# A change to a kernel

A Trainium2 kernel in raw Bass. Each change is traced through the code before it is run; then its result is given, and at the end why.

## The inputs

From the reference program:

~~~python
D_MODEL = 1024
BATCH = 1
SEQ = 512
DEPTH = 2
DEC_BATCH = 8
DEC_SEQ = 4
PAST_LEN = 2048
PAGE_SIZE = 128
N_GLA = (DEPTH + 1) // 2
N_MLA = DEPTH // 2
ALPHA = (2.0 * DEPTH) ** 0.25
BETA = (8.0 * DEPTH) ** -0.25
LN_EPS = 1e-5
RMS_EPS = 1e-6
NEG_INF = -1e30
GLA_HEADS = 4
GLA_DK = D_MODEL // 2 // GLA_HEADS
GLA_DV = D_MODEL // GLA_HEADS
GLA_GATE_RANK = 16
GLA_TAU = 16.0
GLA_CHUNK = 64
GLA_IN = 2 * GLA_HEADS * GLA_DK + 2 * GLA_HEADS * GLA_DV + GLA_GATE_RANK
MLA_HEADS = D_MODEL // 128
MLA_D_NOPE = 128
MLA_D_ROPE = 64
MLA_D_V = 128
MLA_Q_LORA = 3 * D_MODEL // 4
MLA_KV_LORA = D_MODEL // 4
MLA_IN = MLA_Q_LORA + MLA_KV_LORA + MLA_D_ROPE
ROPE_THETA = 10000.0
Q_BLOCK = 128
PEER_HEADS = 8
PEER_N_KEYS = 128
PEER_N_EXPERTS = PEER_N_KEYS ** 2
PEER_TOPK = 16
PEER_D_QUERY = 256
PEER_BLOCK = 128
kernel_name = 'hybrid_gla_mla_peer_step'
~~~

The reference program's inputs, by name, type and shape:

~~~text
x_prompt: float32 [1, 512, 1024]
x_sample: float32 [8, 4, 1024]
c_prompt: float32 [1, 1024]
c_sample: float32 [8, 1024]
cache_ckv: float32 [1, 160, 128, 256]
cache_krope: float32 [1, 160, 128, 64]
state_gla: float32 [1, 8, 4, 128, 256]
page_table: int32 [8, 16]
ada_w: float32 [2, 1024, 6144]
ada_b: float32 [2, 6144]
ln_g: float32 [2, 2, 1024]
ln_b: float32 [2, 2, 1024]
gla_w_in: float32 [1, 1024, 3088]
gla_w_g2: float32 [1, 16, 512]
gla_b_g: float32 [1, 512]
gla_norm_g: float32 [1, 256]
gla_w_o: float32 [1, 1024, 1024]
mla_w_in: float32 [1, 1024, 1088]
mla_g_q: float32 [1, 768]
mla_g_kv: float32 [1, 256]
mla_w_uq: float32 [1, 768, 1536]
mla_w_uk: float32 [1, 256, 8, 128]
mla_w_uv: float32 [1, 256, 8, 128]
mla_w_o: float32 [1, 1024, 1024]
peer_w_q: float32 [2, 1024, 2048]
peer_k1: float32 [2, 128, 128]
peer_k2: float32 [2, 128, 128]
peer_u: float32 [2, 16384, 1024]
peer_v: float32 [2, 16384, 1024]
~~~

## The kernel

This version passes the check below. Parts that the changes do not touch are left out, as marked.

~~~python
import numpy as np
import concourse.bass as bass
from concourse import mybir
from contextlib import ExitStack
F32 = mybir.dt.float32
F32R = mybir.dt.float32r
I32 = mybir.dt.int32
U32 = mybir.dt.uint32
ALU = mybir.AluOpType
ACT = mybir.ActivationFunctionType
AX = mybir.AxisListType.X
P = 128
D = 1024
KC = D // P
SEQ, DEC_B, DEC_T, PAST, PAGE = 512, 8, 4, 2048, 128
NS_TOK = DEC_B * DEC_T
N = SEQ + NS_TOK
HALF = N // 2
TILES = [(i, P) for i in range(SEQ // P)] + [(SEQ // P, NS_TOK)]
NT = len(TILES)
NSEQ = 1 + DEC_B
ALPHA = 4.0 ** 0.25
LN_EPS, RMS_EPS, NEG = 1e-5, 1e-6, -1e30
GH, GDK, GDV, GCH, GTAU = 4, 128, 256, 64, 16.0
# ... lines 25 to 28 left out
PH, NK, TOPK = 8, 128, 16
TROWS, TCOLS = 4, 4
TCAND = TROWS * TOPK + (TOPK - TROWS) * TCOLS
RING = 8
SLOT = 1024
TPG = 4
NBLK = N // 32
# ... lines 36 to 39 left out
PICK = 3
ND = PICK * P
ROWS = TPG + 1
SPREAD = P // NS_TOK
DBLK = ND // 32
STREAM = 32
HEAD_TURNS, CLOSE_TURNS, IN_BUFS, OUT_BUFS = 70, 20, 2, 3
# ... lines 47 to 49 left out
    at, out = 0, {}
# ... lines 51 to 63 left out
    ps, js = p[:NS_TOK], j[:, :NS_TOK]
# ... lines 65 to 87 left out
        self.eng, self.sem, self.n = eng, sem, 0
# ... lines 89 to 98 left out
        self.sem, self.base = sem, base
# ... lines 100 to 103 left out
        self.buf, self.landed, self.used = buf, landed, used
        self.loaded = self.taken = 0
    def load(self, sp, src):
        n = self.loaded
        if n >= RING:
            sp.wait_ge(self.used, n - RING + 1)
        sp.dma_start(self.buf[:, n % RING, 0:src.shape[-1]], src).then_inc(self.landed[n % RING], 16)
        self.loaded = n + 1
    def load_loop(self, sp, srcs, first, count):
        base = self.loaded
# ... lines 114 to 123 left out
        self.taken = n + 1
        return self.buf[:, n % RING, :]
class Arena:
    def __init__(self, buf, width):
        self.buf, self.width, self.at = buf, width, 0
    def __call__(self, *shape, at=None):
        n = int(np.prod(shape))
        if at is not None:
            self.at = at
        a = self.buf[:, self.at:self.at + n]
        self.at += n
        assert self.at <= self.width, (self.at, self.width)
        if len(shape) == 2:
            a = a.rearrange("p (a b) -> p a b", b=shape[1])
        elif len(shape) == 3:
            a = a.rearrange("p (a b c) -> p a b c", b=shape[1], c=shape[2])
        elif len(shape) == 4:
            a = a.rearrange("p (a b c d) -> p a b c d", b=shape[1], c=shape[2], d=shape[3])
        return a
def cols(tile, np_):
    return slice(tile * P, tile * P + np_)
def build(nc, d):
    ctx = ExitStack()
    with ctx:
        sb = lambda name, w, dt=F32: ctx.enter_context(nc.sbuf_tensor(name, [P, w], dt))
        sem = lambda name: ctx.enter_context(nc.semaphore(name))
# ... lines 150 to 153 left out
        def mark(name, per_use):
            handle, base = shared.get(name, (None, 0))
            handle = handle or sem(name)
            shared[name] = (handle, base + per_use)
            return Mark(handle, base)
        ring_buf = sb("ring", RING * SLOT)[:, :].rearrange("p (s c) -> p s c", c=SLOT)
# ... lines 160 to 162 left out
        modT = sb("modT", 2 * 4 * KC * NSEQ)[:, :].rearrange("p (l w k s) -> p l w k s", l=2, w=4, s=NSEQ)
        lay, ncon = const_layout()
        con = sb("con", ncon)
        arena_w, pick_exp_w = 34360, 11100
# ... lines 167 to 171 left out
        arena_buf = sb("arena", arena_w)
        ps = ctx.enter_context(nc.psum_tensor("ps", [P, 8, 512], F32))
# ... lines 174 to 181 left out
        K = {name: con[:, a:a + n] for name, (a, n) in lay.items()}
        ident = K["ident"]
        ring = Ring(ring_buf, [sem(f"slot{i}_landed") for i in range(RING)], sem("slots_used"))
        used = ring.used
        con_in, x_in, stage_over = sem("con_in"), sem("x_in"), sem("stage_over")
        dve_chain = Steps(nc.vector, sem("dve_step"))
        stages, plan = [], [0]
        def reserve(n):
            plan[0] += n
            return plan[0] - n
        def transpose(pe, out, in_):
            return pe.transpose(out, in_, ident[0:in_.shape[0], 0:in_.shape[0]])
# ... lines 194 to 229 left out
        class RowsOfU:
# ... lines 231 to 274 left out
            def steps(self, e, a, b):
                for n in range(a, b):
                    self.step(e, n)
# ... lines 278 to 282 left out
            def turn(self, e, a, b):
                for n in range(a, b):
                    got, out = self.buffers(n)
                    e.wait_ge(*self.landed[n % IN_BUFS](16 * (n // IN_BUFS + 1)))
                    if n >= OUT_BUFS:
                        self.here(e, n - OUT_BUFS)
                    e.transpose(out.rearrange("p (b k r) -> p k b r", b=4, k=KC),
                                got.rearrange("p (k b r) -> p k b r", b=4, k=KC)).then_inc(self.turned.sem, 1)
# ... lines 291 to 299 left out
            def copy_on_act(self, e, n, h):
# ... lines 301 to 305 left out
                e.activation(o, ps[:, 3 + h, :].rearrange("p (k a r) -> p k a r", k=4, a=4), ACT.Copy).then_inc(self.copied.sem, 1)
        def pair(b):
            return ps[:, b:b + 2, 0:HALF]
        def halves(a):
# ... lines 310 to 315 stand in the diff
                k = CGROUPS * step + j
                mm = pe.matmul(ps[rows_of_cgroup(j), bank, :], cond[:, k], slot_of(k)[:, h * 512:(h + 1) * 512],
                               start=(step == 0), stop=(step == KSTEPS - 1), skip_group_check=True)
                if last_use:
                    mm.then_inc(used, 1)
# ... lines 321 to 331 stand in the diff
            colT_ps, colT_done = mark("u_turn_ps", 1).sem, mark("u_turned", 2).sem
            parts_done, rows_ps = mark("q_var__ada_parts", G6), mark("qT_ps__ada_rows_ps", G6)
# ... lines 334 to 350 left out
            def pe(e):
# ... lines 352 to 360 left out
                for n in range(G6):
# ... lines 362 to 368 left out
                    if n:
                        fold(n - 1)
# ... lines 371 to 377 stand in the diff
                mm.then_inc(colT_ps, 1)
            def dve(e):
                e.memset(cond, 0.0).then_inc(cond_ready, 1)
                e.wait_ge(bias_in, 16)
                def row_out(n):
                    e.wait_ge(*rows_ps(n + 1))
                    o = slice(n * D, (n + 1) * D)
                    b = 4 + 2 * (n % 2)
                    e.tensor_tensor(rows[0:NSEQ, o], ps[0:NSEQ, b:b + 2, :].rearrange("p a b -> p (a b)"),
                                    bias[0:NSEQ, o], ALU.add).then_inc(row_done, 1)
                for n in range(G6):
                    e.wait_ge(used, base + RING * (n + 1))
                    if n >= 2:
                        e.wait_ge(*rows_ps(n - 1))
                    b = 2 * (n % 2)
                    e.tensor_copy(parts[:, n % 2], ps[:, b:b + 2, :].rearrange("p a b -> p (a b)")).then_inc(parts_done.sem, 1)
# ... lines 394 to 407 stand in the diff
            xT_ps, hT_done, tmp_done = mark("xT_ps", KC + 1), mark("hT_done", KC), mark("hT_tmp", 2)
# ... lines 409 to 427 left out
            def dve(e):
# ... lines 429 to 432 left out
                e.wait_ge(*tmp_done(1))
# ... lines 434 to 452 stand in the diff
            def sp(e):
# ... lines 454 to 463 left out
            def pe(e):
                if w_o is not None:
                    for g in range(2):
                        def bank_free(t):
                            if g and t >= 3:
# ... lines 469 to 486 stand in the diff
                    [DEC_B, DEC_T, D])).then_inc(rows_in.sem, 16)
                r = 2 * l + which
                e.dma_start(lng, d["ln_g"][r:r + 1, :].broadcast_to([P, D])).then_inc(rows_in.sem, 16)
# ... lines 490 to 496 left out
            def dve(e):
# ... lines 498 to 513 stand in the diff
                def statistics(t, np_):
                    r, one = slice(0, np_), slice(t, t + 1)
                    for g in range(2):
                        ins = e.bn_stats(st[r, t, g], x[r, t, g * 512:(g + 1) * 512])
                    D_(ins)
                    D_(e.bn_aggr(mv[r, t], st[r, t].rearrange("p a b -> p (a b)")))
                    e.tensor_scalar(rstd[r, one], mv[r, t, 1:2], LN_EPS, None, ALU.add).then_inc(var_ready.sem, 1)
# ... lines 521 to 549 left out
        def stage_gla(turner):
# ... lines 551 to 569 left out
            normg = A(GDV)
# ... lines 571 to 577 stand in the diff
            first = lambda name, n: mark(name, n).sem
            g_ps, lsp_done, g_done = first("g_ps__dot_done", NT), first("lsp_done__coef_ready", NT), first("g_done__acc_done", NT)
            B_ps, B_done, D_done, exp_done, kd_done = first("B_ps__dots_gelu", NT), sem("B_done"), sem("D_done"), sem("exp_done"), sem("kd_done")
            vr_done, ket_ps, ket_done = sem("vr_done"), first("ket_ps__v_hi", NT), first("ket_done__u_lo", NT)
            att_ps, att_done, ds_ps, ds_done = first("att_ps__v_lo", NT), first("att_done", NT), sem("ds_ps"), sem("ds_done")
            o_ps = sem("o_ps")
# ... lines 584 to 589 left out
            def sp(e):
# ... lines 591 to 598 left out
                turner.steps(e, 16, 26)
# ... lines 600 to 606 stand in the diff
            def pool(e):
# ... lines 608 to 625 stand in the diff
                    slot = ring.take(e)
# ... lines 627 to 672 left out
                for t, np_ in TILES:
                    for h in range(GH):
# ... lines 675 to 680 stand in the diff
                        e.wait_ge(oT_done, t)
# ... lines 682 to 684 left out
                for t in range(4):
# ... lines 686 to 688 left out
                    for u in range(2):
# ... lines 690 to 693 left out
                        for h in range(GH):
# ... lines 695 to 700 stand in the diff
                        e.wait_ge(o_read, t)
                    for h in range(GH):
# ... lines 703 to 705 left out
                        for u in range(2):
                            n = 2 * t + u
                            if n:
                                mm = e.matmul(o[u * GCH:(u + 1) * GCH], qk[:, h, n * GCH:(n + 1) * GCH],
                                              states[:, n % 3, h * GDV:(h + 1) * GDV], start=False, stop=(u == 1), skip_group_check=True)
# ... lines 711 to 716 stand in the diff
                e.wait_ge(att_done, 5)
                e.wait_ge(qsel_done, 2)
                e.wait_ge(o_read, 4)
                for h in range(GH):
                    o = ps[0:NS_TOK, 2 + h // 2, (h % 2) * GDV:(h % 2 + 1) * GDV]
                    e.matmul(o, attT[0:NS_TOK, 0, h * P:h * P + NS_TOK], vtok[0:NS_TOK, 4, h * GDV:(h + 1) * GDV],
# ... lines 723 to 731 stand in the diff
                        e.wait_ge(ds_done, NCHUNK + max(n - 1, 0))
                        for b in (2 * q, 2 * q + 1):
                            mm = e.matmul(ps[:, 6 + n % 2, (b % 2) * GDV:(b % 2 + 1) * GDV], kem[0:NS_TOK, b, :],
                                          vtok[0:NS_TOK, 4, h * GDV:(h + 1) * GDV], start=True, stop=True)
# ... lines 736 to 741 stand in the diff
                def head_out(m):
                    e.wait_ge(used, base + m + 1)
# ... lines 744 to 766 left out
                for g in range(4):
                    for t, np_ in TILES:
# ... lines 769 to 777 stand in the diff
            def dve(e):
# ... lines 779 to 834 left out
                def statistics(t, np_):
                    o = lambda h: o_of(np_, h)
                    e.wait_ge(o_ps, t + 1 if t < 4 else 8)
                    for h in range(GH):
                        ins = e.bn_stats(st[0:np_, h], o(h))
                    S_(ins)
                    for h in range(GH):
                        ins = e.bn_aggr(mv[0:np_, h], st[0:np_, h])
                    S_(ins)
                    e.tensor_scalar(rstd[0:np_], mv[0:np_, :, 1], LN_EPS, None, ALU.add).then_inc(ovar, 1)
                def normalise(t, np_):
                    o = lambda h: o_of(np_, h)
                    e.wait_ge(ostd, t + 1)
                    S_(e.reciprocal(rstd[0:np_], rstd[0:np_]))
                    if t:
                        e.wait_ge(oT_ps, t)
                    for h in range(GH):
                        ins = e.tensor_scalar(onorm[0:np_, h * GDV:(h + 1) * GDV], o(h), mv[0:np_, h, 0:1], rstd[0:np_, h:h + 1],
                                              ALU.subtract, ALU.mult)
                    ins.then_inc(o_read, 1)
                    e.wait_ge(o_read, t + 1)
                    v = onorm[0:np_].rearrange("p (h v) -> p h v", h=GH)
                    S_(e.tensor_tensor(v, v, normg[0:np_].unsqueeze(1).broadcast_to([np_, GH, GDV]), ALU.mult))
                    e.wait_ge(vr_done, 20)
                    e.tensor_tensor(onorm[0:np_], onorm[0:np_], rtok[0:np_, t], ALU.mult).then_inc(on_done, 1)
# ... lines 860 to 868 left out
                def next_state(n):
# ... lines 870 to 872 left out
                    for h in range(GH):
# ... lines 874 to 878 left out
                        else:
# ... lines 880 to 885 stand in the diff
# ... lines 886 to 891 left out
                    else:
                        e.wait_ge(o_ps, 3)
# ... lines 894 to 899 stand in the diff
                        e.wait_ge(ds_ps, NCHUNK + 4 * h)
                    for b in range(DEC_B):
                        ins = e.tensor_scalar(kem[0:NS_TOK, b], gtok[0:NS_TOK, 4, h * P:(h + 1) * P], K["seqsel"][0:NS_TOK, b:b + 1],
# ... lines 903 to 921 stand in the diff
            here = len(stages)
# ... lines 923 to 1191 left out
        def stage_gates(l, turner):
            A = Arena(arena_buf, arena_w)
            slotT = A(3, N)
            NBLK = DBLK
# ... lines 1196 to 1238 left out
                        e.matmul(o, K["fold"], parts[:, h], start=True, stop=True).then_inc(rows_ps.sem, 1)
# ... lines 1240 to 1282 left out
                    e.dma_start(d["mod"][:, G6 * D:], rows[0:NSEQ]).then_inc(rows_io.sem, 16)
# ... lines 1284 to 1355 left out
            def sp(e):
# ... lines 1357 to 1374 left out
                if ada:
                    turner.all_here(e)
                    e.dma_start(bias[0:NSEQ], d["ada_b"][:, G6 * D:].broadcast_to([NSEQ, G6 * D])).then_inc(bias_in.sem, 16)
                    with e.Fori(1, G6) as i:
                        rows_in(i)
# ... lines 1380 to 1388 stand in the diff
            v_rows_buf = A(TPG, D)
            spread = v_rows_buf[:, 0].rearrange("p (k n) -> p k n", k=KC)
            dots, coef = A(ROWS), A(ROWS)
            flat = hT_buf[:, :]
# ... lines 1393 to 1409 stand in the diff
            def sp(e):
                def turn(i, first=False):
                    for j in range(RING):
                        n, tt = base + j, j % TPG
                        if first:
                            e.wait_ge(used, n - RING + 1)
                        else:
                            e.wait_ge(*(u_lo if j < TPG else v_lo)(i * TPG + (tt + 1 - TPG)))
                        t = i * TPG + tt
                        src = d["peer_uT"][l, bass.ds(t, 1)].rearrange("a p c -> (a p) c") if j < TPG else d["peer_v"][l][:, bass.ds(t * D, D)]
                        e.dma_start(ring_buf[:, n % RING, :], src).then_inc(ring.landed[n % RING], 16)
# ... lines 1421 to 1432 left out
            def pe(e):
                def hidden(t, tt):
# ... lines 1435 to 1437 left out
                    for k in range(KC):
                        m = slice(k * P, (k + 1) * P)
                        for n, (w, v) in enumerate(((hi, 0), (hi, 1), (lo, 0))):
# ... lines 1441 to 1464 stand in the diff
                e.wait_ge(*h_split(1))
# ... lines 1466 to 1472 left out
                def turn(i):
                    hidden(i + 1, 0)
                    hidden(i + 1, 1)
                    output(i)
                    hidden(i + 1, 2)
                    hidden(i + 1, 3)
# ... lines 1479 to 1483 left out
            def act(e):
                def hi_part(t, j):
# ... lines 1486 to 1489 left out
                    else:
                        e.activation(vR[:, tt, 0], ring_buf[:, n % RING, :], ACT.Copy).then_inc(v_hi.sem, 1)
                def gelu(t, tt):
# ... lines 1493 to 1502 stand in the diff
                def picked_gelu(c):
                    e.wait_ge(*dot_done(c * ROWS + ROWS))
                    e.activation(dots, dots, ACT.Gelu).then_inc(gelu_done.sem, 1)
                def turn(t, v, first=False, last=False, load=True):
                    e.wait_ge(*h_ps(t * TPG + 1))
                    hi_part(t, 2)
                    gelu(t, 0)
# ... lines 1510 to 1517 stand in the diff
                        hi_part(t + 1, 0)
# ... lines 1519 to 1574 left out
            def dve(e):
                def u_part(t, tt):
                    e.wait_ge(*u_hi(t * TPG + (tt + 1)))
                    e.tensor_tensor(uR[:, tt % 2, 1], ring_buf[:, (base + tt) % RING, :], uR[:, tt % 2, 0].bitcast(F32), ALU.subtract).then_inc(u_lo.sem, 1)
                def v_part(t, tt):
                    e.wait_ge(*v_hi(t * TPG + (tt + 1)))
# ... lines 1581 to 1591 stand in the diff
                        e.wait_ge(*coef_ready(c))
                    row = u_got[j]
                    e.scalar_tensor_tensor(out=row, in0=row, scalar=1.0, in1=xrow[:, j // TPG], op0=ALU.mult, op1=ALU.mult,
                                           accum_out=dots[:, j:j + 1]).then_inc(dot_done.sem, 1)
# ... lines 1596 to 1599 left out
                def accumulate(c, j):
                    e.wait_ge(*v_here[j](c * 16 + 16))
                    if j == 0:
                        e.wait_ge(*coef_ready(c + 1))
                    if not (isinstance(c, int) and c == 0 and j == 0):
                        e.wait_ge(*acc_done(c * ROWS + j))
# ... lines 1606 to 1623 stand in the diff
                    multiply(t, 0, v)
                    u_part(t, 3)
                    multiply(t, 1, v)
                def second_half(t, v, last=False, rows=True):
# ... lines 1628 to 1640 left out
                    a_lo(t, 2)
# ... lines 1642 to 1648 stand in the diff
                u_part(0, 0)
                u_part(0, 1)
                for v in range(2):
                    e.wait_ge(*xrow_ps(v + 1))
                    b = 4 + 2 * v
# ... lines 1654 to 1684 stand in the diff
                e.sem_inc(used, turns * RING)
# ... lines 1686 to 2172 left out
                e.tensor_tensor(fold_f, K["fold"].unsqueeze(1).broadcast_to(sh), back.unsqueeze(2).broadcast_to(sh), ALU.mult).then_inc(side_dve, 1)
# ... lines 2174 to 2182 left out
        def peer(l, turner):
            stages.append(stage_modulate(l, 1))
# ... lines 2185 to 2191 stand in the diff
        stages.append(stage_gla(rows0))
        stages.append(stage_close(0, 0, w_o="gla_wo", turner=rows0))
# ... lines 2194 to 2197 left out
        stages.append(stage_close(1, 0, w_o="mla_wo", turner=rows1))
# ... lines 2199 to 2244 left out
    ins = {
        "con": con, "rope_tok": rope_tok, "rope_feat": rope_feat,
        "cT": cat([a["c_prompt"], a["c_sample"]]).T.reshape(KC, P, NSEQ).transpose(1, 0, 2).reshape(P, -1),
        "ada_w": a["ada_w"].reshape(2, KC, P, 6, D).transpose(0, 3, 1, 2, 4).reshape(-1, P, D),
        "ada_b": a["ada_b"].reshape(1, -1),
        "x": cat([a["x_prompt"].reshape(SEQ, D), a["x_sample"].reshape(NS_TOK, D)]),
# ... lines 2251 to 2282 left out
    d["mod"] = nc.dram_tensor("mod_rows", (NSEQ, 12 * D), F32, kind="Internal").ap()
# ... lines 2284 to 2298 left out
~~~

## The check

Each version is built for the chip and then run in the instruction-level simulator with its race detector on. The run must end, and the outputs must be finite and agree with the reference within bounds. A version can fail by a data race, a semaphore race, a deadlock, NaN or inf, wrong values, a read of memory that it has not written, or a refusal by the build. The simulator fills memory that was never written with NaN and refuses most reads of bytes that still belong to an earlier tile.

## Change 1, to the kernel above

~~~diff
--- before.py
+++ after.py
@@ -310,6 +310,8 @@
             return a.rearrange("p (h n) -> p h n", h=2)
         CGROUPS = 4
         KSTEPS = KC // CGROUPS
+        FIRST_ROWS, LAYER_ROWS = 2, 6
+        conditioning = lambda: Arena(arena_buf, arena_w)(KC, NS_TOK, at=arena_w - KC * NS_TOK)
         rows_of_cgroup = lambda j: slice(NS_TOK * j, NS_TOK * (j + 1))
         def ada_partial(pe, bank, cond, slot_of, h, step, last_use):
             for j in range(CGROUPS):
@@ -321,11 +323,11 @@
             return mm
         def stage_ada():
             A = Arena(arena_buf, arena_w)
-            G6 = 6
+            G6 = FIRST_ROWS
             rows, bias = A(G6 * D), A(G6 * D)
             cT = A(KC, NSEQ)
-            cond = A(KC, NS_TOK)
             parts = A(2, D)
+            cond = conditioning()
             base = reserve(G6 * RING)
             c_in, bias_in, cond_ready = mark("u_turn_in0", 16).sem, mark("ada_bias_io", 32).sem, mark("u_copied", 2).sem
             row_done, rows_saved = sem("mod_row_done"), bias_in
@@ -371,7 +373,7 @@
                 fold(G6 - 1)
                 ring.taken = G6 * RING
                 e.wait_ge(row_done, G6)
-                for w, q in enumerate((0, 1, 3, 4)):
+                for w, q in enumerate((0, 1)):
                     for k in range(KC):
                         o = (w * KC + k) * NSEQ
                         mm = transpose(e, ps[:, 0, o:o + NSEQ], rows[0:NSEQ, q * D + k * P:q * D + (k + 1) * P])
@@ -394,14 +396,14 @@
                     if n:
                         row_out(n - 1)
                 row_out(G6 - 1)
-                columns_out(e, 0, 0, colT_ps, 1, colT_done)
+                columns_out(e, 0, 0, colT_ps, 1, colT_done, 0, 2)
             return sp, pe, act, dve, pool
-        def columns_out(e, l, bank, ready, n, done):
+        def columns_out(e, l, bank, ready, n, done, a=0, b=4):
             e.wait_ge(ready, n)
-            v = ps[:, bank, 0:4 * KC * NSEQ].rearrange("p (w r) -> p w r", w=4)
-            o = modT[:, l].rearrange("p w k s -> p w (k s)")
-            e.tensor_copy(o[:, 0:4:2], v[:, 0:4:2]).then_inc(done, 1)
-            e.tensor_scalar(o[:, 1:4:2], v[:, 1:4:2], 1.0, None, ALU.add).then_inc(done, 1)
+            v = ps[:, bank, 0:(b - a) * KC * NSEQ].rearrange("p (w r) -> p w r", w=b - a)
+            o = modT[:, l, a:b].rearrange("p w k s -> p w (k s)")
+            e.tensor_copy(o[:, 0:b - a:2], v[:, 0:b - a:2]).then_inc(done, 1)
+            e.tensor_scalar(o[:, 1:b - a:2], v[:, 1:b - a:2], 1.0, None, ALU.add).then_inc(done, 1)
         def stage_modulate(l, which):
             A = Arena(arena_buf, arena_w)
             tmp = A(KC, DEC_B, DEC_T)
@@ -434,19 +436,18 @@
                 o = hT[:, :, SEQ:N].rearrange("p k (s t) -> p k s t", t=DEC_T)
                 e.tensor_tensor(o, tmp, spread(shift), ALU.add).then_inc(tmp_done.sem, 1)
             return sp, pe, act, dve, lambda e: None
-        def stage_close(l, which, w_o=None, yT=None, turner=None):
+        def stage_close(l, which, w_o=None, turner=None):
             A = Arena(arena_buf, arena_w)
-            if yT is not None:
-                y_sample = A(D, at=KC * ND)
+            y_picked, y_sample = A(D), A(D)
             gate = A(2, D)
             lng, lnb = A(D), A(D)
             z = A(2, 512)
             st, mv = A(NT, 2, 6), A(NT, 2)
             rstd, shift = A(NT), A(NT)
             rows_in, z_ready, var_ready, std_ready, coef_ready, x_std, x_gained = (mark(*s) for s in (
-                ("gate_rows_in", 64), ("out_gated", 2 * NT), ("var_ready", NT), ("std_ready", NT), ("norm_coef", NT),
+                ("gate_rows_in", 64), ("out_gated", 2 * NT), ("var_ready__mod_cols_ps", NT), ("std_ready__mod_cols", NT), ("norm_coef", NT),
                 ("x_standard", NT), ("x_gained", NT)))
-            tps = mark("y_tok_ps", NT - 1) if yT is not None else None
+            folded = mark("y_sample_folded", 1) if w_o is None else None
             out_rows = RowProduct(2, reserve(8)) if w_o is not None else None
             here = len(stages)
             y0 = (l * 6 + (5 if which else 2)) * D
@@ -469,18 +470,9 @@
                                 e.wait_ge(*z_ready(t - 2))
                         out_rows.group(e, hT, lambda t: (5 * g + t) % 8, bank_free)
                 else:
-                    for t, np_ in TILES:
-                        if t == 4:
-                            e.wait_ge(*z_ready(2))
-                        if t == PICK:
-                            continue
-                        if t > PICK:
-                            for g in range(2):
-                                mm = e.matmul(ps[0:np_, 2 * (t % 4) + g, :], K["fold"], y_sample[:, g * 512:(g + 1) * 512], start=True, stop=True)
-                        else:
-                            for k in range(KC):
-                                mm = transpose(e, ps[0:np_, 2 * (t % 4) + k // 4, (k % 4) * P:(k % 4 + 1) * P], yT[:, k, cols(t, np_)])
-                        mm.then_inc(tps.sem, 1)
+                    for g in range(2):
+                        mm = e.matmul(ps[0:NS_TOK, g, :], K["fold"], y_sample[:, g * 512:(g + 1) * 512], start=True, stop=True)
+                    mm.then_inc(folded.sem, 1)
             def act(e):
                 e.dma_start(gate[:, 0], d["mod"][0:1, y0:y0 + D].broadcast_to([P, D])).then_inc(rows_in.sem, 16)
                 e.dma_start(gate[0:NS_TOK, 1], d["mod"][1:NSEQ, y0:y0 + D].unsqueeze(1).broadcast_to(
@@ -498,16 +490,20 @@
                 D_ = dve_chain
                 gated = [0]
                 def residual(t, np_, g):
+                    c = slice(g * 512, (g + 1) * 512)
                     if w_o is not None:
                         out_rows.wait(e, g, t)
-                        b = (5 * g + t) % 8
+                        y = ps[0:np_, (5 * g + t) % 8, :]
+                    elif t < PICK:
+                        y = ps[0:np_, 2 + 2 * t + g, :]
+                    elif t == PICK:
+                        y = y_picked[:, c]
                     else:
-                        e.wait_ge(*tps(t + 1 - (t >= PICK)))
-                        b = 2 * (t % 4) + g
+                        e.wait_ge(*folded(1))
+                        y = ps[0:np_, g, :]
                     i = gated[0]
                     gated[0] += 1
-                    c = slice(g * 512, (g + 1) * 512)
-                    e.tensor_tensor(z[0:np_, i % 2], ps[0:np_, b, :], gate[0:np_, t // 4, c], ALU.mult).then_inc(z_ready.sem, 1)
+                    e.tensor_tensor(z[0:np_, i % 2], y, gate[0:np_, t // 4, c], ALU.mult).then_inc(z_ready.sem, 1)
                     e.wait_ge(*z_ready(i + 1))
                     D_(e.scalar_tensor_tensor(out=x[0:np_, t, c], in0=x[0:np_, t, c], scalar=ALPHA,
                                               in1=z[0:np_, i % 2], op0=ALU.mult, op1=ALU.add))
@@ -571,7 +567,18 @@
             st, mv = A(GH, 6), A(GH, 2)
             rstd = A(GH)
             last, last_s = A(GH, NCHUNK), A(GH, DEC_B)
-            base = reserve(24)
+            MROWS = LAYER_ROWS - FIRST_ROWS
+            UNITS = 2 * MROWS
+            bias, cond = A(D), conditioning()
+            parts = tmpA
+            mod_row = lambda r: (bias if r == 0 else vtok[:, r - 1])[0:NSEQ]
+            S0_of = lambda h: S0[:, h] if h < 2 else ke.rearrange("p h n -> p (h n)")[:, 0:DEC_B * GDV] if h == 2 else \
+                gtok[:, 0:4].rearrange("p t c -> p (t c)")
+            mod_io = mark("ada_bias_io", 16 * 2 * MROWS)
+            parts_ps, parts_done = mark("score_ps__ada_parts_ps", MROWS), mark("q_var__ada_parts", UNITS)
+            rows_ps, rows_done = mark("qT_ps__ada_rows_ps", UNITS), mark("qT_done__ada_rows", UNITS)
+            colT_ps, colT_done = mark("var_ready__mod_cols_ps", 1), mark("std_ready__mod_cols", 2)
+            base = reserve(24 + RING * MROWS)
             vr = RowProduct(4, base + 8)
             small_in = sem("gla_small_in")
             qk_done, gl_ps, gl_done = sem("qk_done"), sem("gl_ps"), sem("gl_done")
@@ -600,7 +607,16 @@
                 weights(16, 20)
                 turner.steps(e, 26, 36)
                 weights(20, 24)
-                turner.steps(e, 36, HEAD_TURNS)
+                turner.steps(e, 36, 46)
+                at = 46
+                for r, n in enumerate((57, 61, 67, HEAD_TURNS)):
+                    for j in range(RING):
+                        if r == 0 and j == 4:
+                            turner.steps(e, at, 52)
+                            at = 52
+                        ring.load(e, d["ada_w"][(FIRST_ROWS + r) * RING + j])
+                    turner.steps(e, at, n)
+                    at = n
                 turner.flush(e, HEAD_TURNS)
                 for t, np_ in TILES:
                     e.dma_start(x[0:np_, t, :], d["x"][t * P:t * P + np_, :]).then_inc(x_in, 16)
@@ -608,18 +624,38 @@
                 e.dma_start(wgl, d["gla_wgl"]).then_inc(small_in, 16)
                 e.dma_start(wg2[0:17], d["gla_wg2"]).then_inc(small_in, 16)
                 e.dma_start(normg, d["gla_norm_g"].broadcast_to([P, GDV])).then_inc(small_in, 16)
-                for h in range(2):
-                    e.dma_start(S0[:, h].rearrange("p (b v) -> p b v", b=DEC_B), d["state_gla"][:, h].rearrange("b k v -> k b v")).then_inc(S0_in[h], 16)
+                def state_in(h):
+                    e.dma_start(S0_of(h).rearrange("p (b v) -> p b v", b=DEC_B), d["state_gla"][:, h].rearrange("b k v -> k b v")).then_inc(S0_in[h % 2], 16)
+                def bias_in(r):
+                    q = (FIRST_ROWS + r) * D
+                    e.dma_start(mod_row(r), d["ada_b"][:, q:q + D].broadcast_to([NSEQ, D])).then_inc(mod_io.sem, 16)
+                def row_out(r):
+                    q = (FIRST_ROWS + r) * D
+                    e.wait_ge(*rows_done(2 * r + 2))
+                    e.dma_start(d["mod"][:, q:q + D], mod_row(r)).then_inc(mod_io.sem, 16)
+                state_in(0)
+                state_in(1)
+                bias_in(0)
+                e.wait_ge(ket_ps, NT)
+                state_in(2)
+                for r in range(1, MROWS):
+                    e.wait_ge(o_ps, r)
+                    e.wait_ge(*mod_io(16 * r))
+                    bias_in(r)
                 e.wait_ge(ds_done, NCHUNK)
+                state_in(3)
                 e.dma_start(d["o_gla_p"].rearrange("h k v -> k h v"),
                             states[:, NCHUNK % 3].rearrange("p (h v) -> p h v", h=GH)).then_inc(sp_out, 16)
                 for h in range(GH):
                     e.wait_ge(ds_done, NCHUNK + 4 * (h + 1))
-                    v = S0[:, h % 2].rearrange("p (b v) -> p b v", b=DEC_B)
+                    v = S0_of(h).rearrange("p (b v) -> p b v", b=DEC_B)
                     e.dma_start(d["o_gla_s"][:, h].rearrange("b k v -> k b v"), v).then_inc(s_out[h % 2], 16)
-                    e.wait_ge(s_out[h % 2], 16 * (h // 2 + 1))
-                    if h + 2 < GH:
-                        e.dma_start(v, d["state_gla"][:, h + 2].rearrange("b k v -> k b v")).then_inc(S0_in[h % 2], 16)
+                e.wait_ge(*mod_io(16 * MROWS))
+                for r in range(MROWS):
+                    row_out(r)
+                for h in range(2):
+                    e.wait_ge(s_out[h], 32)
+                e.wait_ge(*mod_io(16 * 2 * MROWS))
                 e.wait_ge(sp_out, 16)
             def pe(e):
                 def head_product(m):
@@ -675,6 +711,23 @@
                         mm = transpose(e, ps[0:np_, t, h * P:(h + 1) * P], ke[:, h, cols(t, np_)])
                     mm.then_inc(ket_ps, 1)
                 e.wait_ge(ket_done, NT)
+                def mod_products(i):
+                    r, h = divmod(i, 2)
+                    if i:
+                        e.wait_ge(*rows_done(i))
+                    for step in range(KSTEPS):
+                        if h == 0:
+                            for k in range(CGROUPS * step, CGROUPS * (step + 1)):
+                                n = mod_slot + r * RING + k
+                                e.wait_ge(ring.landed[n % RING], 16 * (n // RING + 1))
+                        mm = ada_partial(e, 4, cond, lambda k: ring_buf[:, (mod_slot + k) % RING], h, step, h == 1)
+                    if h == 0:
+                        mm.then_inc(parts_ps.sem, 1)
+                def mod_fold(i):
+                    e.wait_ge(*parts_done(i + 1))
+                    e.matmul(ps[0:NS_TOK, 4, :], K["fold"], parts, start=True, stop=True).then_inc(rows_ps.sem, 1)
+                mod_slot = ring.taken
+                ring.taken += RING * MROWS
                 def out_tile(t, np_):
                     e.wait_ge(on_done, t + 1)
                     if t:
@@ -695,6 +748,8 @@
                             mm = e.matmul(ps[:, 6 + h // 2, (h % 2) * GDV:(h % 2 + 1) * GDV], gtok[r, t, h * P:(h + 1) * P],
                                           vtok[r, t, h * GDV:(h + 1) * GDV], start=True, stop=True)
                         mm.then_inc(ds_ps, 1)
+                        if u == 0 and t:
+                            mod_products(t - 1)
                     e.wait_ge(att_done, t + 1)
                     e.wait_ge(ds_done, 2 * t + 1)
                     if t:
@@ -711,6 +766,7 @@
                     mm.then_inc(o_ps, 1)
                     if t:
                         out_tile(t - 1, P)
+                        mod_fold(t - 1)
                 for h in range(GH):
                     mm = e.matmul(ps[0:NS_TOK, 5, h * P:h * P + NS_TOK], qk[:, GH + h, SEQ:N], qk[:, h, SEQ:N], start=True, stop=True)
                 mm.then_inc(att_ps, 1)
@@ -723,9 +779,10 @@
                              start=True, stop=False, skip_group_check=True)
                     e.wait_ge(S0_in[h % 2], 16 * (h // 2 + 1))
                     for b in range(DEC_B):
-                        mm = e.matmul(o, qsel[:, h, b * NS_TOK:(b + 1) * NS_TOK], S0[:, h % 2, b * GDV:(b + 1) * GDV],
+                        mm = e.matmul(o, qsel[:, h, b * NS_TOK:(b + 1) * NS_TOK], S0_of(h)[:, b * GDV:(b + 1) * GDV],
                                       start=False, stop=(b == DEC_B - 1), skip_group_check=True)
                     mm.then_inc(o_ps, 1)
+                    mod_products(3 + h)
                     e.wait_ge(kem_done, h + 1)
                     for q in range(4):
                         n = 4 * h + q
@@ -736,6 +793,15 @@
                         mm.then_inc(ds_ps, 1)
                     if h == 0:
                         out_tile(3, P)
+                    mod_fold(3 + h)
+                mod_products(UNITS - 1)
+                mod_fold(UNITS - 1)
+                e.wait_ge(*rows_done(6))
+                for w in range(2):
+                    for k in range(KC):
+                        o = (w * KC + k) * NSEQ
+                        mm = transpose(e, ps[:, 5, o:o + NSEQ], mod_row(1 + w)[:, k * P:(k + 1) * P])
+                mm.then_inc(colT_ps.sem, 1)
                 out_tile(4, NS_TOK)
             def act(e):
                 S_ = Steps(e, sem("gla_act_step"))
@@ -769,9 +835,19 @@
                         vr.wait(e, g, t)
                         o = (vtok if g < 2 else rtok)[0:np_, t, (g % 2) * 512:(g % 2 + 1) * 512]
                         e.activation(o, ps[0:np_, bank_vr(g, t), :], ACT.Copy if g < 2 else ACT.Silu).then_inc(vr_done, 1)
+                def mod_parts(i):
+                    if i % 2:
+                        e.wait_ge(used, base + 24 + RING * (i // 2 + 1))
+                    else:
+                        e.wait_ge(*parts_ps(i // 2 + 1))
+                    e.activation(parts, ps[:, 4, :], ACT.Copy).then_inc(parts_done.sem, 1)
                 for t, np_ in TILES:
+                    if t == 4:
+                        for i in range(4, UNITS - 1):
+                            mod_parts(i)
                     e.wait_ge(ovar, t + 1)
                     e.activation(rstd[0:np_], rstd[0:np_], ACT.Sqrt).then_inc(ostd, 1)
+                    mod_parts(t if t < 4 else UNITS - 1)
                     e.wait_ge(oT_ps, t + 1)
                     v = ps[:, 0:2, :].rearrange("p b (k n) -> p (b k) n", k=4)
                     e.activation(hT[:, :, cols(t, np_)], v[:, :, 0:np_], ACT.Copy).then_inc(oT_done, 1)
@@ -880,6 +956,12 @@
                             ins = e.tensor_copy(states[:, 1, c], dS)
                     ins.then_inc(ds_done, 1)
                     e.wait_ge(ds_done, n + 1)
+                def mod_row_made(i):
+                    r, h = divmod(i, 2)
+                    e.wait_ge(*mod_io(16 * (r + 1)))
+                    e.wait_ge(*rows_ps(i + 1))
+                    o = mod_row(r)[:, h * 512:(h + 1) * 512]
+                    e.tensor_tensor(o, ps[0:NSEQ, 4, :], o, ALU.add).then_inc(rows_done.sem, 1)
                 mask_att(0, P)
                 next_state(0)
                 for t in range(4):
@@ -894,6 +976,8 @@
                         S_(e.memset(attT[:, 0], 0.0))
                         mask_att(4, NS_TOK)
                     normalise(t, P)
+                    if t:
+                        mod_row_made(t - 1)
                     turner.turn(e, 53 + 2 * t, 54 + 2 * t)
                 for h in range(GH):
                     if h:
@@ -903,19 +987,24 @@
                                               None, ALU.mult)
                     ins.then_inc(kem_done, 1)
                     e.wait_ge(S0_in[h % 2], 16 * (h // 2 + 1))
+                    if h == GH - 1:
+                        statistics(4, NS_TOK)
                     for q in range(4):
                         n = 4 * h + q
                         e.wait_ge(ds_ps, NCHUNK + n + 1)
                         for b in (2 * q, 2 * q + 1):
-                            s = S0[:, h % 2, b * GDV:(b + 1) * GDV]
-                            ins = e.scalar_tensor_tensor(out=s, in0=s, scalar=last_s[:, h, b:b + 1],
+                            v = S0_of(h)[:, b * GDV:(b + 1) * GDV]
+                            ins = e.scalar_tensor_tensor(out=v, in0=v, scalar=last_s[:, h, b:b + 1],
                                                          in1=ps[:, 6 + n % 2, (b % 2) * GDV:(b % 2 + 1) * GDV], op0=ALU.mult, op1=ALU.add)
                         ins.then_inc(ds_done, 1)
-                        if q % 2:
-                            turner.turn(e, 60 + 2 * h + q // 2, 61 + 2 * h + q // 2)
-                statistics(4, NS_TOK)
-                turner.turn(e, 68, HEAD_TURNS)
-                normalise(4, NS_TOK)
+                        if q and h < GH - 1:
+                            turner.turn(e, 59 + 3 * h + q, 60 + 3 * h + q)
+                    if h == GH - 1:
+                        turner.turn(e, 69, HEAD_TURNS)
+                        normalise(4, NS_TOK)
+                    mod_row_made(3 + h)
+                mod_row_made(UNITS - 1)
+                columns_out(e, 0, 5, *colT_ps(1), colT_done.sem, 2, 4)
             return sp, pe, act, dve, pool
         def stage_search(l, turner):
             A = Arena(arena_buf, arena_w)
@@ -1380,9 +1469,8 @@
             return sp, pe, act, dve, pool
         def stage_experts(l, turner):
             A = Arena(arena_buf, pick_exp_w)
-            Y = A(KC, ND)
-            y_sample = A(D)
-            gel = [Y[:, 0], Y[:, 1], A(ND), A(ND)]
+            acc, y_sample = A(D), A(D)
+            gel = A(TPG, ND)
             gt = [x.rearrange("p t c -> p (t c)")[:, v * DBLK * P:(v + 1) * DBLK * P].rearrange("p (b n) -> p b n", n=P) for v in range(2)]
             assert 2 * DBLK * P <= 3 * D
             xrow = A(2, D)
@@ -1393,17 +1481,14 @@
             u_got = [flat[:, j * D:(j + 1) * D] for j in range(TPG)] + [x[:, 3]]
             v_got = [v_rows_buf[:, j] for j in range(TPG)] + [x[:, 4]]
             hR, aR, uR, vR = hD, aD, uD, vD
-            ACC, KEPT = 6, 2
-            acc = ps[:, ACC:ACC + 2, :].rearrange("p b n -> p (b n)")
             turns = NK // TPG
             base = reserve(turns * RING)
             n_slots = TPG * turns
             g_in = [mark(f"G_stored{v}", 16 * turns // 2) for v in range(2)]
-            h_ps, h_read, a_hi_done, a_done, y_ps, y_read = (mark(*s) for s in (
-                ("H_ps", n_slots), ("H_read", n_slots + 2), ("A_hi", n_slots), ("A_done", n_slots + 2),
-                ("Y_ps", KC * turns + 1), ("Y_read", (KC - KEPT) * turns + 2)))
+            h_ps, h_read, a_hi_done, a_done, y_ps = (mark(*s) for s in (
+                ("H_ps", n_slots), ("H_read", n_slots + 2), ("A_hi", n_slots), ("A_done", n_slots + 2), ("Y_ps", n_slots + TPG)))
             u_hi, v_hi, u_lo, v_lo, g_mul = (mark(s, n_slots) for s in ("W_hi", "ket_ps__v_hi", "ket_done__u_lo", "att_ps__v_lo", "G_multiplied"))
-            h_split, zeroed, xrow_ps, xrow_done = mark("h_split", 3), mark("Y_zero", 3), mark("oT_done__xrow_ps", 2), mark("o_read__xrow_done", 2)
+            h_split, zeroed, xrow_ps, xrow_done = mark("h_split", 3), mark("Y_zero", 2), mark("oT_done__xrow_ps", 2), mark("o_read__xrow_done", 2)
             dot_done, coef_ready, acc_done, gelu_done = (mark(*s) for s in (
                 ("g_ps__dot_done", ROWS * turns), ("lsp_done__coef_ready", turns), ("g_done__acc_done", ROWS * turns), ("B_ps__dots_gelu", turns)))
             u_here, v_here = ([mark(f"{k}_row{j}", 16 * turns) for j in range(ROWS)] for k in "uv")
@@ -1441,24 +1526,18 @@
                             mm = e.matmul(ps[:, tt % 2, 0:ND], w[:, m], hR[:, v, k], start=(k == 0 and n == 0), stop=(k == KC - 1 and n == 2))
                     mm.then_inc(h_ps.sem, 1)
                 def output(t):
-                    e.wait_ge(*v_lo(t * TPG + TPG))
-                    e.wait_ge(*a_done(t * TPG + (TPG + 2)))
                     whole = isinstance(t, int)
-                    for m in range(KC):
-                        if m >= KEPT:
-                            e.wait_ge(*y_read(t * (KC - KEPT) + (m - KEPT + 1)))
-                        rows = slice(m * P, (m + 1) * P)
-                        for tt in range(TPG):
-                            hi, lo = vR[:, tt, 0], vR[:, tt, 1]
-                            for n, (w, v) in enumerate(((hi, 0), (hi, 1), (lo, 0))):
-                                begins, ends = tt == 0 and n == 0, tt == TPG - 1 and n == 2
-                                if m < KEPT:
-                                    mm = e.matmul(ps[:, 2 + m, 0:ND], w[:, rows], aR[:, v, tt],
-                                                  start=(begins and whole and t == 0), stop=(ends and whole and t == turns - 1))
-                                else:
-                                    mm = e.matmul(ps[:, 4 + m % 2, 0:ND], w[:, rows], aR[:, v, tt], start=begins, stop=ends)
+                    for tt in range(TPG):
+                        e.wait_ge(*v_lo(t * TPG + (tt + 1)))
+                        e.wait_ge(*a_done(t * TPG + (tt + 3)))
+                        begins, ends = whole and t == 0 and tt == 0, whole and t == turns - 1 and tt == TPG - 1
+                        for i in range(PICK):
+                            for g in range(2):
+                                for n, (a, v) in enumerate(((0, 0), (0, 1), (1, 0))):
+                                    mm = e.matmul(ps[:, 2 + 2 * i + g, :], aR[:, a, tt, cols(i, P)], vR[:, tt, v, g * 512:(g + 1) * 512],
+                                                  start=(begins and n == 0), stop=(ends and n == 2))
                         mm.then_inc(y_ps.sem, 1)
-                e.sem_inc(y_ps.sem, 1)
+                e.sem_inc(y_ps.sem, TPG)
                 for k in range(KC):
                     mm = transpose(e, ps[:, 4 + k // 4, (k % 4) * P:(k % 4 + 1) * P], hT[:, k, cols(PICK, P)])
                 mm.then_inc(xrow_ps.sem, 1)
@@ -1493,10 +1572,10 @@
                     e.wait_ge(*h_ps(t * TPG + (tt + 1)))
                     if not (isinstance(t, int) and t == 0):
                         e.wait_ge(*a_done(t * TPG + (tt - 1)))
-                    e.activation(gel[tt], ps[:, tt % 2, 0:ND], ACT.Gelu).then_inc(h_read.sem, 1)
+                    e.activation(gel[:, tt], ps[:, tt % 2, 0:ND], ACT.Gelu).then_inc(h_read.sem, 1)
                 def a_hi(t, tt):
                     e.wait_ge(*g_mul(t * TPG + (tt + 1)))
-                    e.activation(aR[:, 0, tt], gel[tt], ACT.Copy).then_inc(a_hi_done.sem, 1)
+                    e.activation(aR[:, 0, tt], gel[:, tt], ACT.Copy).then_inc(a_hi_done.sem, 1)
                 def gates(t, v):
                     src = d["G"][0:DBLK].rearrange("b p c -> p b c")[:, :, bass.ds(t * (TPG * 32), TPG * 32)]
                     e.dma_start(gt[v], src).then_inc(g_in[v].sem, 16)
@@ -1510,8 +1589,8 @@
                     e.wait_ge(*h_ps(t * TPG + 2))
                     hi_part(t, 3)
                     gelu(t, 1)
-                    e.wait_ge(*y_ps(t * KC + 1))
                     for j in range(TPG, RING):
+                        e.wait_ge(*y_ps(t * TPG + (j - TPG + 1)))
                         hi_part(t, j)
                     if not last:
                         e.wait_ge(*h_ps(t * TPG + 3))
@@ -1581,11 +1660,11 @@
                     e.tensor_tensor(vR[:, tt, 1], ring_buf[:, (base + TPG + tt) % RING, :], vR[:, tt, 0].bitcast(F32), ALU.subtract).then_inc(v_lo.sem, 1)
                 def multiply(t, tt, v):
                     e.wait_ge(*h_read(t * TPG + (tt + 3)))
-                    g = gel[tt].rearrange("p (b n) -> p b n", n=32)
+                    g = gel[:, tt].rearrange("p (b n) -> p b n", n=32)
                     e.tensor_tensor(g, g, gt[v][:, :, tt * 32:(tt + 1) * 32], ALU.mult).then_inc(g_mul.sem, 1)
                 def a_lo(t, tt):
                     e.wait_ge(*a_hi_done(t * TPG + (tt + 1)))
-                    e.tensor_tensor(aR[:, 1, tt], gel[tt], aR[:, 0, tt].bitcast(F32), ALU.subtract).then_inc(a_done.sem, 1)
+                    e.tensor_tensor(aR[:, 1, tt], gel[:, tt], aR[:, 0, tt].bitcast(F32), ALU.subtract).then_inc(a_done.sem, 1)
                 def dot(c, j):
                     e.wait_ge(*u_here[j](c * 16 + 16))
                     if j == 0 and not (isinstance(c, int) and c == 0):
@@ -1606,18 +1685,13 @@
                     o = acc if j < TPG else y_sample
                     e.scalar_tensor_tensor(out=o, in0=v_got[j], scalar=coef[:, j:j + 1], in1=o, op0=ALU.mult, op1=ALU.add
                                            ).then_inc(acc_done.sem, 1)
-                def add_y(t, first=False):
+                def picked_rows(t, first=False):
                     if not first:
                         coefficients(t - 1)
-                    for m in range(KC):
-                        if m >= KEPT:
-                            e.wait_ge(*y_ps(t * KC + (m + 2)))
-                            e.tensor_tensor(Y[:, m], Y[:, m], ps[:, 4 + m % 2, 0:ND], ALU.add).then_inc(y_read.sem, 1)
-                        if m < TPG:
-                            if not first:
-                                accumulate(t - 1, m)
-                        else:
-                            dot(t, m - TPG)
+                        for j in range(TPG):
+                            accumulate(t - 1, j)
+                    for j in range(TPG):
+                        dot(t, j)
                 def first_half(t, pair_of, v):
                     u_part(t, 2)
                     e.wait_ge(*g_in[v](pair_of * 16 + 16))
@@ -1642,7 +1716,6 @@
                     if rows:
                         dot(t - 1, TPG)
                     a_lo(t, 3)
-                e.sem_inc(y_read.sem, 2)
                 e.sem_inc(a_done.sem, 2)
                 e.wait_ge(*h_split(2))
                 e.tensor_tensor(hR[:, 1], hT[:, :, 0:ND], hR[:, 0].bitcast(F32), ALU.subtract).then_inc(h_split.sem, 1)
@@ -1654,31 +1727,28 @@
                     e.tensor_copy(xrow[:, v].rearrange("p (a k r) -> p k a r", a=4, k=KC),
                                   ps[:, b:b + 2, :].rearrange("p b (k a r) -> p (b k) a r", a=4, r=STREAM)).then_inc(xrow_done.sem, 1)
                 e.wait_ge(*xrow_done(2))
-                e.memset(Y[:, KEPT:].rearrange("p k n -> p (k n)"), 0.0).then_inc(zeroed.sem, 1)
                 e.memset(acc, 0.0).then_inc(zeroed.sem, 1)
                 e.memset(y_sample, 0.0).then_inc(zeroed.sem, 1)
-                e.wait_ge(*zeroed(3))
+                e.wait_ge(*zeroed(2))
                 first_half(0, 0, 0)
                 second_half(0, 0, rows=False)
                 first_half(1, 0, 1)
-                add_y(0, first=True)
+                picked_rows(0, first=True)
                 second_half(1, 1)
                 with e.Fori(0, turns // 2 - 2) as i:
                     for u in (1, 2):
                         first_half(i * 2 + (u + 1), i + 1, (u + 1) % 2)
-                        add_y(i * 2 + u)
+                        picked_rows(i * 2 + u)
                         second_half(i * 2 + (u + 1), (u + 1) % 2)
                 first_half(turns - 2, turns // 2 - 1, 0)
-                add_y(turns - 3)
+                picked_rows(turns - 3)
                 second_half(turns - 2, 0)
                 first_half(turns - 1, turns // 2 - 1, 1)
-                add_y(turns - 2)
+                picked_rows(turns - 2)
                 second_half(turns - 1, 1, last=True)
-                add_y(turns - 1)
+                picked_rows(turns - 1)
                 accumulate(turns - 2, TPG)
                 dot(turns - 1, TPG)
-                for m in range(KEPT):
-                    e.tensor_copy(Y[:, m], ps[:, 2 + m, 0:ND])
                 coefficients(turns - 1)
                 for j in range(ROWS):
                     accumulate(turns - 1, j)
@@ -2185,7 +2255,7 @@
             stages.append(stage_search(l, turner))
             stages.append(stage_gates(l, turner))
             stages.append(stage_experts(l, turner))
-            stages.append(stage_close(l, 1, yT=Arena(arena_buf, arena_w)(KC, ND)))
+            stages.append(stage_close(l, 1))
         stages.append(stage_ada())
         stages.append(stage_modulate(0, 0))
         rows0 = RowsOfU(0)
~~~

### Trace

1. Hunks in order.
- `FIRST_ROWS, LAYER_ROWS = 2, 6`; `conditioning()` takes 256 columns at 34360 - 256 = 34104.
- `stage_ada`: `G6` = 2, `cond` moved to 34104, columns w = 0, 1 only. `columns_out` gains `a, b`.
- `stage_close`: `y_picked`, `y_sample` at arena columns 0 and 1024; tiles 0 to 2 read PSUM banks 2 to 7; the fold uses banks 0 and 1; `tps` is removed, `folded` added.
- `stage_gla`: four mod rows (q = 2..5) as 8 units on bank 4, columns on bank 5; rows kept in `bias` and `vtok[:, 0:3]`; heads 2 and 3 of the state kept in `ke` and `gtok[:, 0:4]`; pool DMAs on `mod_io`, `S0_in`, `s_out`; 32 more ring slots; turner indices renumbered.
- `stage_experts`: output in token rows on banks 2 to 7, accumulated over all turns; `Y`, `y_read`, `add_y` removed; `y_ps` counts per slot.
- `peer` calls `stage_close(l, 1)`.

2. Ada columns. With a, b = 0, 2 the copy takes w = 0 and the add takes w = 1. In gla, a, b = 2, 4 takes `mod_row(1 + w)`, that is q = 3 and 4, the same order as the old `(0, 1, 3, 4)`. `*colT_ps(1)` fills `ready, n`. The values agree. `cond` must survive until gla; `stage_modulate` prints only a 256-column `tmp` at column 0. The gla arena's full extent is left out, so no sum can be formed.

3. Is `vtok` overwritten early? `bias_in(r)` waits `o_ps >= r`, and `o_ps` = r follows tile r-1's products, including its state products earlier on the PE queue. The Trainium skill's TensorE page states that matmuls complete in program order, so `vtok[:, r-1]` is finished with.

4. State space: `ke` has 4 x 544 = 2176 columns and 2048 are used. `state_in(2)` waits `ket_ps` = 5, after the transposes that read `ke`. `state_in(3)` waits `ds_done` = 8, after every prompt read of `gtok`; sample tile 4 of `gtok` is untouched. Byte lifetimes close on the printed lines.

5. Bank 4, units 0, 1 and 7. `mod_products(0)` writes four 32-row groups; ACT copies after `parts_ps` 1; the fold waits `parts_done` 1; DVE reads after `rows_ps` 1; `mod_products(1)` waits `rows_done(1)`. For odd i ACT waits `used` at base + 24 + 8(i//2+1), raised by that unit's last matmul. Unit 7 follows the same chain with 56 = 24 + 32. The transposes on bank 5 come after `att_done` 5, which the sample section waits. No pair is unordered.

6. Could the new waits cycle? PE tile t runs products t-1 after chunk 2t's `ds_ps` and needs `rows_done(t-1)`, made by DVE in trip t-1 from the fold at the end of PE tile t-1. Unit 3: PE at h = 0 needs `mod_row_made(2)`, which follows `normalise(3)`, which needs `oT_ps` 3 and `ostd` 4; ACT's trip 3 does its Sqrt before `mod_parts(3)`. At h = 3 DVE runs `statistics(4)` after `o_ps` = 8; ACT first does units 4 to 6, all fed by PE before that head's state products. No cycle.

7. SP loads against turns: row 1 waits row 0's slots, freed by `mod_products(1)` in tile 2 with rows up to 56 already loaded; row 2 waits `mod_products(3)` with rows up to 60 loaded; row 3 waits `mod_products(5)` with rows up to 66. DVE's indices at heads 0 to 2 are 60..62, 63..65, 66..68, then 69. Each needed row is loaded before its gate.

8. `mod_io`: each bias load after the first follows `e.wait_ge(*mod_io(16 * r))`, so at most one is in flight. The row stores start after 64 and are awaited together at 128. No partial count is consumed.

9. Does `S0_in` have the same protection? `state_in(0)` raises `S0_in[0]` by 16 and `state_in(2)` raises the same semaphore, since `S0_in[h % 2]`. Between them pool executes `state_in(1)`, `bias_in(0)` and `e.wait_ge(ket_ps, NT)`. `ket_ps` counts PE transposes of `ke`; none of them reads S0. The first printed waits on `S0_in[0]` for 16 are PE's and DVE's in the sample loops, long after.

10. The old code reloaded only after `ds_done` reached NCHUNK + 4(h+1), which DVE reaches after its own `S0_in` wait, plus `s_out`. The change drops those waits for the reload. Now both DMAs can be in flight, and `S0_in[0] >= 16` can be met by increments of `state_in(2)` while `state_in(0)` still lands.

11. Might the pool queue order them? The Trainium skill's DMA page says completion on one queue is not ordered, and that two DMAs in flight sharing a semaphore let a wait pass before the first has landed. `S0_in[1]` is shared too, by `state_in(1)` and `state_in(3)`: `state_in(3)` waits `ds_done` = 8, `bias_in` rows and `mod_io`; the waits for 16 at h = 1 come later. Parts of PE's and DVE's earlier code are left out, but no printed wait between `state_in(0)` and `state_in(2)` proves that the first landed.

12. Stores: `s_out[0]` takes heads 0 and 2 and is awaited only at 32, the full total, so sharing is harmless there.

13. Experts. `y_ps` starts at 4; `hi_part(t, j)` waits 4t + j - 3, which is output t-1's slot j - 4 finished. `a_done` starts at 2; slot tt of turn t waits 4t + tt + 3, met by that slot's `a_lo`. Starts occur once per bank, at t = 0, tt = 0, n = 0. The xrow transposes on banks 4 to 7 are read by DVE before its first `a_lo`.

14. Close: banks 2 + 2t + g match 2 + 2i + g; `acc` and `y_picked` both sit at column 0, the samples at 1024. The removed `tps` waits leave banks 2 to 7 ordered only by the stage change, whose code is left out; other stages hand over ACT results the same unseen way.

15. Weighing: one fault follows from printed lines, two loads per `S0_in` semaphore with waits that either can satisfy. It exists on every schedule as a missing order, though a queue treated as completing in order would hide it. The conditioning area and stage change are secondary unknowns. The forecast is a semaphore race on `S0_in`.

Verdict before the run: it fails with a semaphore race (chance of passing: 33 in 100).

### Result

The version passed the check. It also gave the right result on a Trainium2 chip.

## Why change 1 passed

A near version failed with a semaphore race:

~~~text
SemaphoreRace: DVE (I-11967) waits for semaphore $116 ada_bias_io >= 48, which can be met by Pool (I-17777) (incremented it to 48) and also by Pool (I-17783) (incremented it to 80): on hardware the wait may pass after either.
~~~

From that version to this one:

~~~diff
--- before.py
+++ after.py
@@ -641,4 +641,5 @@
                 for r in range(1, MROWS):
                     e.wait_ge(o_ps, r)
+                    e.wait_ge(*mod_io(16 * r))
                     bias_in(r)
                 e.wait_ge(ds_done, NCHUNK)
@@ -650,4 +651,5 @@
                     v = S0_of(h).rearrange("p (b v) -> p b v", b=DEC_B)
                     e.dma_start(d["o_gla_s"][:, h].rearrange("b k v -> k b v"), v).then_inc(s_out[h % 2], 16)
+                e.wait_ge(*mod_io(16 * MROWS))
                 for r in range(MROWS):
                     row_out(r)
~~~

The riskiest place is `mod_io`, one semaphore shared by four bias loads and four row stores, all issued by Pool. `stage_ada` already takes 32 of `ada_bias_io`, so DVE's wait for row 0, `mod_io(16)`, is the 48 in the message. `bias_in(0)` brings the count to 48 and `bias_in(2)` to 80. In the near version `bias_in(2)` waited only for `o_ps`, and that orders it neither after DVE's wait nor after an earlier load's landing, so the wait could be met by either (instructions by count, so likely).

This version puts `e.wait_ge(*mod_io(16 * r))` before `bias_in(r)`: each load has landed in full before the next is issued, so a count of 16(r+1) can only mean row r. The second added line, `e.wait_ge(*mod_io(16 * MROWS))`, does the same for the stores. Without it, no `mod_io` wait stands between `bias_in(3)` and `row_out(0)`; whether that alone would fail was not run separately.

The rule comes from the message and from the Trainium skill's DMA page: when DMAs share a semaphore that is awaited at a partial count, the wait is unambiguous if each increment that it does not count is ordered after the wait or after the increments that it counts. The final wait for 128 takes the full total.

The trace in hindsight. Steps 10 and 15 went wrong; what step 9 read off the printed lines holds. Steps 10 and 15 took the pair `state_in(0)` and `state_in(2)` on `S0_in[h % 2]`, with waits for 16, as a semaphore race that the printed lines establish. The run reported none, and the chip's result was right. The printed code shows no wait that proves `state_in(0)` landed before `state_in(2)` was issued: `e.wait_ge(ket_ps, NT)` counts transposes. By the DMA page the concern is fair, and why the checker accepts it is not settled by the message or the printed lines. One pass on a chip does not prove the order there.

The false move was to call a missing printed wait a fault "on every schedule". Step 11 itself noted DVE and PE code left out, yet step 15 said that the fault "follows from printed lines".

Step 8 was right: it named the serialising wait on `mod_io`, recounted 64 and 128 correctly, and so closed the place where the near version failed. The counts in steps 5, 7 and 13 also hold.

To carry over. When several DMAs share one semaphore with waits at partial counts, check that each is ordered after the earlier total has been reached or after every wait that does not count it, and add the base left by earlier stages to the count. Where no such order is printed, treat the race as a suspicion rather than a certainty.
